# A change to a kernel

A Trainium2 kernel in Tile. Each change is traced through the code before it is run; then its result is given, and at the end why.

## The inputs

From the reference program:

~~~python
D_MODEL = 1024
BATCH = 1
SEQ = 1024
DEPTH = 1
D_INNER = 2 * D_MODEL
D_ATTN = D_INNER // 2
D_SSM = D_INNER - D_ATTN
SB_HEAD_DIM = 64
SB_HEADS = D_ATTN // SB_HEAD_DIM
SSM_HEAD_DIM = 64
SSM_HEADS = D_SSM // SSM_HEAD_DIM
SSM_GROUPS = 2
SSM_STATE = 128
CONV_WIDTH = 4
SSD_CHUNK = 128
Q_BLOCK = 128
NORM_EPS = 1e-6
D_XBC = D_SSM + 2 * SSM_GROUPS * SSM_STATE
D_PROJ = 4 * D_ATTN + D_XBC + SSM_HEADS + D_SSM
DT_MIN = 1e-3
DT_MAX = 1e-1
kernel_name = "hybrid_stickbreak_ssd_layer"
_drawn_inputs = setup_inputs
def setup_inputs(seed: int = 0) -> dict:
    key = jax.random.key(seed)
    ks = jax.random.split(key, 16)
    f = jnp.float32
    nrm = jax.random.normal
    x = nrm(ks[0], (BATCH, SEQ, D_MODEL), f)
    c = nrm(ks[1], (BATCH, D_MODEL), f)
    w_ada = nrm(ks[2], (DEPTH, D_MODEL, 3 * D_MODEL), f) * D_MODEL ** -0.5
    b_ada = 0.02 * nrm(ks[3], (DEPTH, 3 * D_MODEL), f)
    norm_in_gain = 1.0 + 0.1 * nrm(ks[4], (DEPTH, D_MODEL), f)
    w_in = nrm(ks[5], (DEPTH, D_MODEL, D_PROJ), f) * D_MODEL ** -0.5
    conv_w = nrm(ks[6], (DEPTH, CONV_WIDTH, D_XBC), f) * CONV_WIDTH ** -0.5
    conv_b = 0.02 * nrm(ks[7], (DEPTH, D_XBC), f)
    dt0 = jnp.exp(jax.random.uniform(ks[8], (DEPTH, SSM_HEADS), f, math.log(DT_MIN), math.log(DT_MAX)))
    dt_bias = dt0 + jnp.log(-jnp.expm1(-dt0))
    a_log = jnp.log(jax.random.uniform(ks[9], (DEPTH, SSM_HEADS), f, 1.0, 16.0))
    d_skip = 1.0 + 0.1 * nrm(ks[10], (DEPTH, SSM_HEADS), f)
    sb_norm_gain = 1.0 + 0.1 * nrm(ks[11], (DEPTH, D_ATTN), f)
    ssm_norm_gain = 1.0 + 0.1 * nrm(ks[12], (DEPTH, D_SSM), f)
    w_out = nrm(ks[13], (DEPTH, D_INNER, D_MODEL), f) * D_INNER ** -0.5
    norm_f_gain = 1.0 + 0.1 * nrm(ks[14], (D_MODEL,), f)
    return {"x": x, "c": c, "w_ada": w_ada, "b_ada": b_ada, "norm_in_gain": norm_in_gain,
            "w_in": w_in, "conv_w": conv_w, "conv_b": conv_b, "dt_bias": dt_bias,
            "a_log": a_log, "d_skip": d_skip, "sb_norm_gain": sb_norm_gain,
            "ssm_norm_gain": ssm_norm_gain, "w_out": w_out, "norm_f_gain": norm_f_gain}
def setup_inputs(seed=0):
    import zlib
    import numpy as np
    out = dict(_drawn_inputs(seed))
    spreads = {}
    factors = {'conv_b': 7.982, 'd_skip': 4.35}
    for name, (base, spread) in spreads.items():
        noise = np.random.default_rng([zlib.crc32(name.encode()), seed]).standard_normal(out[name].shape)
        drawn = base * np.exp(spread * noise) if base else spread * noise
        out[name] = jnp.asarray(drawn.astype(out[name].dtype))
    for name, factor in factors.items():
        out[name] = (out[name] * factor).astype(out[name].dtype)
    return out
~~~

## The kernel

This version passes the check below. Lines that stand in the diff are not repeated here, as marked.

~~~python
from contextlib import ExitStack
import concourse.bass as bass
import concourse.tile as tile
from concourse import mybir
from concourse.masks import make_identity
from concourse._compat import with_exitstack
F32 = mybir.dt.float32
F32R = mybir.dt.float32r
AF = mybir.ActivationFunctionType
ALU = mybir.AluOpType
AX = mybir.AxisListType
P = 128
S = 1024
D = 1024
KT = 8
TB = 8
HALF = 512
DP = 6672
EPS = 1e-6
C_Q, C_K, C_V, C_Z, C_XBC, C_DT, C_ZS = 0, 1024, 2048, 3072, 4096, 5632, 5648
@with_exitstack
def hybrid_layer_kernel(
    ctx: ExitStack,
    tc: tile.TileContext,
    x: bass.AP,
    c: bass.AP,
    w_ada: bass.AP,
    b_ada: bass.AP,
    norm_in_gain: bass.AP,
    w_in: bass.AP,
    conv_w: bass.AP,
    conv_b: bass.AP,
    dt_bias: bass.AP,
    a_log: bass.AP,
    d_skip: bass.AP,
    sb_norm_gain: bass.AP,
    ssm_norm_gain: bass.AP,
    w_out: bass.AP,
    norm_f_gain: bass.AP,
    out: bass.AP,
):
    nc = tc.nc
    V, A, G, T, SP = nc.vector, nc.scalar, nc.gpsimd, nc.tensor, nc.sync
    cp = ctx.enter_context(tc.tile_pool(name="cp", bufs=1))
    hp = ctx.enter_context(tc.tile_pool(name="hp", bufs=1))
    wp = ctx.enter_context(tc.tile_pool(name="wp", bufs=2))
    sp = ctx.enter_context(tc.tile_pool(name="sp", bufs=2))
    dr = ctx.enter_context(tc.tile_pool(name="dr", bufs=1, space=bass.MemoryType.DRAM))
    pj = ctx.enter_context(tc.tile_pool(name="pj", bufs=3, space=bass.MemoryType.PSUM))
    pz = ctx.enter_context(tc.tile_pool(name="pz", bufs=2, space=bass.MemoryType.PSUM))
    pt = ctx.enter_context(tc.tile_pool(name="pt", bufs=2, space=bass.MemoryType.PSUM))
    pv = ctx.enter_context(tc.tile_pool(name="pv", bufs=1, space=bass.MemoryType.PSUM))
    uid = [0]
    def mk(pool, tag, shape, dtype=F32, bufs=None):
        uid[0] += 1
        kw = {} if bufs is None else {"bufs": bufs}
        return pool.tile(shape, dtype, tag=tag, name=f"{tag}_{uid[0]}", **kw)
    def const(name, shape, dtype=F32):
        return cp.tile(shape, dtype, tag=name, name=name)
    def big(dtype=F32):
# ... lines 61 to 79 stand in the diff
    A.dma_start(rows[8:24, :], b_ada[:, 0:2048].rearrange("o (k p) -> (o k) p", p=P))
    A.dma_start(rows[24:32, :], norm_in_gain.rearrange("o (k p) -> (o k) p", p=P))
    A.dma_start(rows[32:80, :], conv_w.rearrange("o t (k p) -> (o t k) p", p=P))
    A.dma_start(rows[80:92, :], conv_b.rearrange("o (k p) -> (o k) p", p=P))
    A.dma_start(rows[92:100, :], sb_norm_gain.rearrange("o (k p) -> (o k) p", p=P))
    A.dma_start(rows[100:108, :], ssm_norm_gain.rearrange("o (k p) -> (o k) p", p=P))
    dsk = const("dsk", [8, 2])
    A.dma_start(dsk, d_skip.rearrange("o (k e) -> (o k) e", e=2))
    dsk_rows = const("dsk_rows", [8, P])
    V.tensor_copy(dsk_rows.rearrange("k (e r) -> k e r", e=2),
                  dsk.unsqueeze(2).broadcast_to([8, 2, 64]))
    dtb = const("dtb", [P, 16])
# ... lines 92 to 97 stand in the diff
    V.tensor_copy(cols, pr[:, :P])
    pr = bank(pv, "pv")
    T.transpose(pr[:, :8], dsk_rows, ident[0:8, 0:8])
    dcol = const("dcol", [P, 8])
    V.tensor_copy(dcol, pr[:, :8])
    cw = const("cw", [P, 60])
    V.tensor_scalar_mul(cw, cols[:, 32:92], 0.5)
    cact = const("cact", [P, 8])
    A.activation(cact, cols[:, 0:8], AF.Tanh, scale=0.5)
    V.scalar_tensor_tensor(cact, cact, 1.0, cols[:, 0:8], op0=ALU.add, op1=ALU.mult)
    V.tensor_scalar_mul(cact, cact, 0.5)
# ... lines 109 to 114 stand in the diff
    for i in range(TB):
# ... lines 116 to 121 stand in the diff
        A.activation(rstd[:, i:i + 1], ssq[:, i:i + 1], AF.Sqrt, scale=1.0 / D, bias=eps_t[:, 0:1])
        V.reciprocal(rstd[:, i:i + 1], rstd[:, i:i + 1])
# ... lines 124 to 138 stand in the diff
        V.tensor_scalar(gsc[:, k:k + 1], gsc[:, k:k + 1], 1.0, cols[:, 24 + k:25 + k],
                        op0=ALU.add, op1=ALU.mult)
        hh = hp.tile([P, S], F32R, tag=f"hh{k}", name=f"hh{k}")
        hl = hp.tile([P, S], F32R, tag=f"hl{k}", name=f"hl{k}")
        hf = mk(sp, "at", [P, S], bufs=2)
        for hb in range(2):
            ptt = bank(pt, "pt")
            for q in range(4):
                i = hb * 4 + q
                T.transpose(ptt[:, q * P:(q + 1) * P], xt[i][:, k * P:(k + 1) * P], ident)
# ... lines 149 to 212 stand in the diff
    den = tmp3[:, 1, :]
    V.tensor_scalar_add(den, ex, 2.0)
    V.reciprocal(den, den)
    V.tensor_tensor(ex, ex, den, op=ALU.mult)
    usq = den
    V.tensor_tensor(usq, ex, ex, op=ALU.mult)
    ser = tmp3[:, 2, :]
    NT = 10
    V.tensor_scalar(ser, usq, 1.0 / (2 * NT + 1), 1.0 / (2 * NT - 1), op0=ALU.mult, op1=ALU.add)
    for n in range(NT - 2, -1, -1):
        V.tensor_tensor(ser, ser, usq, op=ALU.mult)
        V.tensor_scalar_add(ser, ser, 1.0 / (2 * n + 1))
    V.tensor_tensor(ser, ser, ex, op=ALU.mult)
    dt_t = const("dt_t", [P, TB, 16])
# ... lines 227 to 233 stand in the diff
    T.matmul(pr[:, 0:P], tri, ldf, start=True, stop=True)
    T.matmul(pr[:, P:2 * P], trigt, ldf, start=True, stop=True)
    T.matmul(pr[:, 2 * P:3 * P], ldf, tri, start=True, stop=True)
    acum = const("acum", [P, TB, 16])
    V.tensor_copy(acum.rearrange("p i h -> p (i h)"), pr[:, 0:P])
    dte = const("dte", [P, TB, 16])
    A.activation(dte.rearrange("p i h -> p (i h)"), pr[:, P:2 * P], AF.Exp)
    acT = mk(sp, "cbm", [P, 2, P], bufs=2)[:, 0, :]
# ... lines 242 to 273 stand in the diff
            ts_ = slice(ch * P, (ch + 1) * P)
            abc = mk(sp, "be", [P, 8, P], bufs=3)
            r0 = ch * 16 + 8 * g
            A.dma_start(abc, acT_d[r0:r0 + 8, :].unsqueeze(0).broadcast_to([P, 8, P]))
            m = mk(sp, "at", [P, 8, P], bufs=2)
            for h in range(8):
                V.tensor_scalar(m[:, h, :], abc[:, h, :], acum[:, ch, 8 * g + h:8 * g + h + 1], 0.0,
                                op0=ALU.subtract, op1=ALU.min)
            A.activation(m, m, AF.Exp)
            A.activation(abc, abc, AF.Exp)
            cd = mk(sp, "cd", [P, 8], bufs=2)
            V.tensor_copy(cd, abc[:, :, P - 1])
            pc = bank(pt, "pt")
            T.matmul(pc[:, 0:P], Bt[:, ts_], Ct[:, ts_], start=True, stop=True)
            T.transpose(pc[:, P:2 * P], Bt[:, ts_], ident)
            cbm = mk(sp, "cbm", [P, 2, P], bufs=2)
            V.tensor_tensor(cbm[:, 0, :], pc[:, 0:P], tri, op=ALU.mult)
            V.tensor_copy(cbm[:, 1, :], pc[:, P:2 * P])
            V.tensor_tensor(m, m, cbm[:, 0:1, :].broadcast_to([P, 8, P]), op=ALU.mult)
            px = bank(pt, "pt")
            for j in range(4):
                T.transpose(px[:, j * P:(j + 1) * P], xs[4 * g + j][:, ts_], ident)
            xd = mk(sp, "yo", [P, 2, 8, 64], bufs=2)
            V.tensor_tensor(xd[:, 0], px.rearrange("p (h r) -> p h r", r=64),
                            dt_t[:, ch, hs].unsqueeze(2).broadcast_to([P, 8, 64]), op=ALU.mult)
            py = bank(pz, "pz")
            if ch > 0:
                G.tensor_tensor(abc, abc, Ct[:, ts_].unsqueeze(1).broadcast_to([P, 8, P]), op=ALU.mult)
            for j in range(4):
                for e in range(2):
                    h = 2 * j + e
                    po = py[64 * e:64 * e + 64, j * P:(j + 1) * P]
                    T.matmul(po, xd[:, 0, h, :], m[:, h, :], start=True, stop=(ch == 0))
                if ch > 0:
                    for e in range(2):
                        h = 2 * j + e
                        po = py[64 * e:64 * e + 64, j * P:(j + 1) * P]
                        T.matmul(po, st[:, h, :], abc[:, h, :], start=False, stop=True)
            for j in range(4):
                jj = 4 * g + j
                V.scalar_tensor_tensor(xs[jj][:, ts_], xs[jj][:, ts_], dcol[:, jj:jj + 1],
                                       py[:, j * P:(j + 1) * P], op0=ALU.mult, op1=ALU.add)
            if ch < TB - 1:
                G.tensor_tensor(xd[:, 1], xd[:, 0],
                                dte[:, ch, hs].unsqueeze(2).broadcast_to([P, 8, 64]), op=ALU.mult)
                pst = bank(pv, "pv")
                T.matmul(pst, cbm[:, 1, :], xd[:, 1].rearrange("p h r -> p (h r)"), start=True, stop=True)
                nst = mk(sp, "st", [P, 8, 64], bufs=2)
                psv = pst.rearrange("p (h r) -> p h r", r=64)
                if ch == 0:
                    V.tensor_copy(nst, psv)
                else:
# ... lines 326 to 333 stand in the diff
            A.activation(th[:, sl], ps[b], AF.Tanh, scale=0.5)
            V.scalar_tensor_tensor(th[:, sl], th[:, sl], 1.0, ps[b], op0=ALU.add, op1=ALU.mult)
        V.tensor_tensor(xs[j], xs[j], th, op=ALU.mult)
        SP.dma_start(u_d[j], xs[j])
        if j == 0:
            A.activation(sq_s, xs[j], AF.Square)
        else:
# ... lines 341 to 350 stand in the diff
            T.matmul(pr_[:, i:i + 1], sq[:, i * P:(i + 1) * P], ones[:, 0:1], start=True, stop=True)
        r = const(name, [P, TB])
# ... lines 353 to 369 stand in the diff
            sl = slice(b * HALF, (b + 1) * HALF)
            for e in range(2):
                lo, hi = 64 * e, 64 * e + 64
                ol, oh = 64 * (1 - e), 64 * (1 - e) + 64
# ... lines 374 to 380 stand in the diff
        for b in range(2):
            sl = slice(b * HALF, (b + 1) * HALF)
            for e in range(2):
# ... lines 384 to 440 stand in the diff
            else:
                sq = mk(sp, "th", [P, S], bufs=1)
                A.activation(sq[:, sl], pav, AF.Square)
# ... lines 444 to 490 stand in the diff
            for n, (y, w) in enumerate(((yh, w_h[k]), (yh, w_l[k]), (yl, w_h[k]))):
# ... lines 492 to 526 stand in the diff
        A.activation(sq, r, AF.Square, accum_out=fs[:, i:i + 1])
        A.activation(fs[:, i:i + 1], fs[:, i:i + 1], AF.Sqrt, scale=1.0 / D, bias=eps_t[:, 0:1])
        V.reciprocal(fs[:, i:i + 1], fs[:, i:i + 1])
        V.scalar_tensor_tensor(r, r, fs[:, i:i + 1], gf_b, op0=ALU.mult, op1=ALU.mult)
        SP.dma_start(out[0, i * P:(i + 1) * P, :], r)
_INS = ["x", "c", "w_ada", "b_ada", "norm_in_gain", "w_in", "conv_w", "conv_b", "dt_bias", "a_log",
        "d_skip", "sb_norm_gain", "ssm_norm_gain", "w_out", "norm_f_gain"]
_OUTS = [((1, S, D), "float32")]
def kernel(**inputs):
    import numpy as _np
    import concourse.bacc as _bacc
    import concourse.tile as _tile
    from concourse import mybir as _mybir
    from concourse.bass_utils import run_bass_kernel_spmd as _run
    nc = _bacc.Bacc("TRN2", target_bir_lowering=False, num_devices=1)
    arrays, args = {}, []
    for name in _INS:
        a = _np.ascontiguousarray(inputs[name])
        arrays[f"in_{name}_dram"] = a
        args.append(nc.dram_tensor(f"in_{name}_dram", a.shape, _mybir.dt.from_np(a.dtype), kind="ExternalInput").ap())
    for i, (shape, dtype) in enumerate(_OUTS):
        dt = _mybir.dt.from_np(_np.dtype(dtype))
        args.append(nc.dram_tensor(f"out_{i}_dram", shape, dt, kind="ExternalOutput").ap())
    with _tile.TileContext(nc) as tc:
        hybrid_layer_kernel(tc, *args)
    r = _run(nc, [arrays], core_ids=[0])
    got = tuple(r.results[0][f"out_{i}_dram"] for i in range(len(_OUTS)))
    return got[0]
~~~

## The check

Each version is built for the chip and then run in the instruction-level simulator with its race detector on. The run must end, and the outputs must be finite and agree with the reference within bounds. A version can fail by a data race, a semaphore race, a deadlock, NaN or inf, wrong values, a read of memory that it has not written, or a refusal by the build. The simulator fills memory that was never written with NaN and refuses most reads of bytes that still belong to an earlier tile. Tile gives a tile its slot at its first write; tiles of one tag take their slots in the order in which the code first writes them, while other ready work may be reordered; a deadlock over slots is found when the kernel is built.

## Change 1, to the kernel above

~~~diff
--- before.py
+++ after.py
@@ -61,19 +61,6 @@
         return mk(sp, "big", [P, S], dtype, bufs=8)
     def bank(pool, tag):
         return mk(pool, tag, [P, HALF])
-    ident = const("ident", [P, P])
-    make_identity(nc, ident)
-    ones = const("ones", [P, P])
-    G.memset(ones, 1.0)
-    tri = const("tri", [P, P])
-    G.affine_select(out=tri, in_=ones, compare_op=ALU.is_ge, fill=0.0, base=0,
-                    pattern=[[1, P]], channel_multiplier=-1)
-    trigt = const("trigt", [P, P])
-    G.affine_select(out=trigt, in_=ones, compare_op=ALU.is_gt, fill=0.0, base=0,
-                    pattern=[[-1, P]], channel_multiplier=1)
-    eps_t = const("eps_t", [P, 2])
-    G.memset(eps_t[:, 0:1], EPS)
-    G.memset(eps_t[:, 1:2], 4.0 * EPS)
     rows = mk(sp, "cbm", [P, 2, P], bufs=2)[:, 0, :]
     G.memset(rows, 0.0)
     A.dma_start(rows[0:8, :], c.rearrange("o (k p) -> (o k) p", p=P))
@@ -92,6 +79,19 @@
     A.dma_start(dtb, dt_bias.broadcast_to([P, 16]))
     alog = const("alog", [P, 16])
     A.dma_start(alog, a_log.broadcast_to([P, 16]))
+    ident = const("ident", [P, P])
+    make_identity(nc, ident)
+    ones = const("ones", [P, P])
+    G.memset(ones, 1.0)
+    tri = const("tri", [P, P])
+    G.affine_select(out=tri, in_=ones, compare_op=ALU.is_ge, fill=0.0, base=0,
+                    pattern=[[1, P]], channel_multiplier=-1)
+    trigt = mk(sp, "yo", [P, S], bufs=2)[:, 0:P]
+    G.affine_select(out=trigt, in_=ones, compare_op=ALU.is_gt, fill=0.0, base=0,
+                    pattern=[[-1, P]], channel_multiplier=1)
+    eps_t = const("eps_t", [P, 2])
+    G.memset(eps_t[:, 0:1], EPS)
+    G.memset(eps_t[:, 1:2], 4.0 * EPS)
     pr = bank(pv, "pv")
     T.transpose(pr[:, :P], rows, ident)
     cols = const("cols", [P, P])
@@ -109,6 +109,84 @@
     aneg = const("aneg", [P, 16])
     A.activation(aneg, alog, AF.Exp)
     V.tensor_scalar_mul(aneg, aneg, -1.0)
+    def run(gen):
+        for _ in gen:
+            pass
+    def chain(*gens):
+        for g_ in gens:
+            yield from g_
+    def weave(*parts):
+        live = [[g_, tot, 0.0] for g_, tot in parts]
+        while live:
+            it = min(live, key=lambda z: z[2] / z[1])
+            try:
+                it[2] += next(it[0])
+            except StopIteration:
+                live.remove(it)
+    h_hi, h_lo = [None] * KT, [None] * KT
+    def split_w(raw, hi_ap, lo_ap):
+        A.copy(hi_ap, raw)
+        G.tensor_tensor(lo_ap, raw, hi_ap.bitcast(F32), op=ALU.subtract)
+    def wtile(dtype, tag):
+        return mk(wp, tag, [P, S], dtype)
+    def load_f(col):
+        raw = wtile(F32, "raw")
+        SP.dma_start(raw[:, :KT * P].rearrange("p (k f) -> p k f", f=P),
+                     w_in[0][:, col:col + P].rearrange("(k p) f -> p k f", p=P))
+        return raw
+    def split_f(raw):
+        n = KT * P
+        whi, wlo = wtile(F32R, "whi"), wtile(F32R, "wlo")
+        split_w(raw[:, :n], whi[:, :n], wlo[:, :n])
+        return whi, wlo
+    def mm_f(ps, whi, wlo, k):
+        ws = slice(k * P, (k + 1) * P)
+        for n, (w, h) in enumerate(((whi, h_hi[k]), (whi, h_lo[k]), (wlo, h_hi[k]))):
+            for b in range(2):
+                T.matmul(ps[b], w[:, ws], h[:, b * HALF:(b + 1) * HALF],
+                         start=(k == 0 and n == 0), stop=(k == KT - 1 and n == 2))
+    def inproj_f(col, res):
+        whi, wlo = split_f(load_f(col))
+        ps = [bank(pj, "pj"), bank(pj, "pj")]
+        for k in range(KT):
+            mm_f(ps, whi, wlo, k)
+            yield 1.3
+        res.append(ps)
+    def inproj_v(vc, with_dt, v_tiles, dt_raw):
+        n = 272 if with_dt else 256
+        wts = {}
+        for k0, k1 in (((0, 3), (3, 6), (6, 8)) if with_dt else ((0, 4), (4, 8))):
+            nk = k1 - k0
+            if k0 < 6:
+                raw, whi, wlo = wtile(F32, "raw"), wtile(F32R, "whi"), wtile(F32R, "wlo")
+            else:
+                raw = mk(sp, "th", [P, S], bufs=1)
+                whi, wlo = mk(sp, "yo", [P, S], F32R, bufs=2), mk(sp, "yo", [P, S], F32R, bufs=2)
+            rv = raw[:, :nk * n].rearrange("p (k f) -> p k f", f=n)
+            rs = slice(k0 * P, k1 * P)
+            SP.dma_start(rv[:, :, :256], w_in[0][rs, C_V + vc * 256:C_V + (vc + 1) * 256]
+                         .rearrange("(k p) f -> p k f", p=P))
+            if with_dt:
+                SP.dma_start(rv[:, :, 256:272], w_in[0][rs, C_DT:C_DT + 16]
+                             .rearrange("(k p) f -> p k f", p=P))
+            split_w(raw[:, :nk * n], whi[:, :nk * n], wlo[:, :nk * n])
+            for k in range(k0, k1):
+                wts[k] = (whi, wlo, slice((k - k0) * n, (k - k0 + 1) * n))
+        for i in range(TB):
+            ps = bank(pj, "pj")
+            ts_ = slice(i * P, (i + 1) * P)
+            for k in range(KT):
+                whi, wlo, ws = wts[k]
+                T.matmul(ps[:, :n], h_hi[k][:, ts_], whi[:, ws], start=(k == 0), stop=False)
+                T.matmul(ps[:, :n], h_hi[k][:, ts_], wlo[:, ws], start=False, stop=False)
+                T.matmul(ps[:, :n], h_lo[k][:, ts_], whi[:, ws], start=False, stop=(k == KT - 1))
+            for j in range(2):
+                A.copy(v_tiles[j][:, i * P:(i + 1) * P], ps[:, j * P:(j + 1) * P])
+            if with_dt:
+                V.tensor_tensor(dt_raw[:, i, :], ps[:, 256:272], dtb, op=ALU.add)
+            yield 2.6
+    def v_alloc():
+        return [mk(sp, "v", [P, S], bufs=3) for _ in range(2)]
     xt = []
     ssq = const("ssq", [P, TB])
     rstd = const("rstd", [P, TB])
@@ -116,6 +194,25 @@
         t = big()
         SP.dma_start(t, x[0, i * P:(i + 1) * P, :])
         xt.append(t)
+    def aw_tile(k, s):
+        n = 2 * k + s
+        if n < 8:
+            tag = f"h{'hl'[s]}{7 - k}"
+            return hp.tile([P, KT, P], F32, tag=tag, name=f"aw{n}")
+        tag, bufs = (("bc", 4), ("be", 3), ("bc", 4), ("be", 3), ("bc", 4), ("be", 3), ("bc", 4), ("v", 3))[n - 8]
+        return mk(sp, tag, [P, KT, P], bufs=bufs)
+    aws = []
+    first = []
+    for k in range(KT):
+        pair = []
+        for s in range(2):
+            aw = aw_tile(k, s)
+            SP.dma_start(aw, w_ada[0][:, s * D + k * P:s * D + (k + 1) * P]
+                         .rearrange("(k p) f -> p k f", p=P))
+            pair.append(aw)
+        aws.append(pair)
+        if k < 2:
+            first.append(load_f(C_XBC + (10 if k == 0 else 8) * P))
     for i in range(TB):
         junk = mk(sp, "om", [P, 1028], bufs=2)
         A.activation(junk[:, :S], xt[i], AF.Square, accum_out=ssq[:, i:i + 1])
@@ -124,15 +221,14 @@
         V.tensor_scalar_mul(xt[i], xt[i], rstd[:, i:i + 1])
     shc = const("shc", [P, 8])
     gsc = const("gsc", [P, 8])
-    h_hi, h_lo = [], []
+    first = [split_f(r_) for r_ in first]
+    ps_c = [bank(pj, "pj"), bank(pj, "pj")]
+    ps_b = [bank(pj, "pj"), bank(pz, "pz")]
     for k in range(KT):
         pa = bank(pv, "pv")
         for s in range(2):
-            aw = mk(sp, "be", [P, KT, P], bufs=3)
-            SP.dma_start(aw, w_ada[0][:, s * D + k * P:s * D + (k + 1) * P]
-                         .rearrange("(k p) f -> p k f", p=P))
             for kk in range(KT):
-                T.matmul(pa[:, s:s + 1], aw[:, kk, :], cact[:, kk:kk + 1],
+                T.matmul(pa[:, s:s + 1], aws[k][s][:, kk, :], cact[:, kk:kk + 1],
                          start=(kk == 0), stop=(kk == KT - 1))
         V.tensor_tensor(shc[:, k:k + 1], pa[:, 0:1], cols[:, 8 + k:9 + k], op=ALU.add)
         V.tensor_tensor(gsc[:, k:k + 1], pa[:, 1:2], cols[:, 16 + k:17 + k], op=ALU.add)
@@ -149,64 +245,50 @@
             sl = slice(hb * HALF, (hb + 1) * HALF)
             A.activation(hf[:, sl], ptt, AF.Identity, scale=gsc[:, k:k + 1], bias=shc[:, k:k + 1])
         V.tensor_copy(hh, hf)
-        (V if k % 2 else G).tensor_tensor(hl, hf, hh.bitcast(F32), op=ALU.subtract)
-        h_hi.append(hh)
-        h_lo.append(hl)
-    def split_w(raw, hi_ap, lo_ap):
-        A.copy(hi_ap, raw)
-        G.tensor_tensor(lo_ap, raw, hi_ap.bitcast(F32), op=ALU.subtract)
-    def wtile(dtype, tag):
-        return mk(wp, tag, [P, 1088], dtype)
-    def inproj_f(col):
-        raw, whi, wlo = wtile(F32, "raw"), wtile(F32R, "whi"), wtile(F32R, "wlo")
-        n = KT * P
-        SP.dma_start(raw[:, :n].rearrange("p (k f) -> p k f", f=P),
-                     w_in[0][:, col:col + P].rearrange("(k p) f -> p k f", p=P))
-        split_w(raw[:, :n], whi[:, :n], wlo[:, :n])
-        ps = [bank(pj, "pj"), bank(pj, "pj")]
-        for k in range(KT):
-            ws = slice(k * P, (k + 1) * P)
-            for w, hs in ((whi, (h_hi[k], h_lo[k])), (wlo, (h_hi[k],))):
-                for hi_i, h in enumerate(hs):
-                    for b in range(2):
-                        T.matmul(ps[b], w[:, ws], h[:, b * HALF:(b + 1) * HALF],
-                                 start=(k == 0 and w is whi and hi_i == 0),
-                                 stop=(k == KT - 1 and w is wlo))
-        return ps
-    def inproj_v(vc, with_dt, v_tiles, dt_raw):
-        n = 272 if with_dt else 256
-        wts = []
-        for kh in range(2):
-            raw, whi, wlo = wtile(F32, "raw"), wtile(F32R, "whi"), wtile(F32R, "wlo")
-            rv = raw[:, :4 * n].rearrange("p (k f) -> p k f", f=n)
-            rs = slice(kh * HALF, (kh + 1) * HALF)
-            SP.dma_start(rv[:, :, :256], w_in[0][rs, C_V + vc * 256:C_V + (vc + 1) * 256]
-                         .rearrange("(k p) f -> p k f", p=P))
-            if with_dt:
-                SP.dma_start(rv[:, :, 256:272], w_in[0][rs, C_DT:C_DT + 16]
-                             .rearrange("(k p) f -> p k f", p=P))
-            split_w(raw[:, :4 * n], whi[:, :4 * n], wlo[:, :4 * n])
-            wts.append((whi, wlo))
-        for i in range(TB):
-            ps = bank(pj, "pj")
-            ts_ = slice(i * P, (i + 1) * P)
-            for k in range(KT):
-                whi, wlo = wts[k // 4]
-                ws = slice((k % 4) * n, (k % 4 + 1) * n)
-                T.matmul(ps[:, :n], h_hi[k][:, ts_], whi[:, ws], start=(k == 0), stop=False)
-                T.matmul(ps[:, :n], h_hi[k][:, ts_], wlo[:, ws], start=False, stop=False)
-                T.matmul(ps[:, :n], h_lo[k][:, ts_], whi[:, ws], start=False, stop=(k == KT - 1))
-            for j in range(2):
-                A.copy(v_tiles[j][:, i * P:(i + 1) * P], ps[:, j * P:(j + 1) * P])
-            if with_dt:
-                V.tensor_tensor(dt_raw[:, i, :], ps[:, 256:272], dtb, op=ALU.add)
-    def v_alloc():
-        return [mk(sp, "v", [P, S], bufs=3) for _ in range(2)]
+        V.tensor_tensor(hl, hf, hh.bitcast(F32), op=ALU.subtract)
+        h_hi[k], h_lo[k] = hh, hl
+        mm_f(ps_c, *first[0], k)
+        mm_f(ps_b, *first[1], k)
+    def conv_post(j, ps, dst):
+        u = mk(sp, "om", [P, 1028], bufs=2)
+        G.memset(u[:, 0:3], 0.0)
+        for b in range(2):
+            A.copy(u[:, 3 + b * HALF:3 + (b + 1) * HALF], ps[b])
+        V.tensor_scalar(dst, u[:, 3:3 + S], cw[:, 36 + j:37 + j], cw[:, 48 + j:49 + j],
+                        op0=ALU.mult, op1=ALU.add)
+        for tap in range(2, -1, -1):
+            V.scalar_tensor_tensor(dst, u[:, tap:tap + S], cw[:, 12 * tap + j:12 * tap + j + 1],
+                                   dst, op0=ALU.mult, op1=ALU.add)
+        th = mk(sp, "th", [P, S], bufs=1)
+        A.activation(th, dst, AF.Tanh)
+        V.scalar_tensor_tensor(dst, th, 1.0, dst, op0=ALU.add, op1=ALU.mult)
+    def conv_tile(j, dst):
+        res = []
+        yield from inproj_f(C_XBC + j * P, res)
+        conv_post(j, res[0], dst)
+    u_d = dr.tile([KT, P, S], F32, tag="u_d", name="u_d")
+    y_d = dr.tile([KT, P, S], F32, tag="y_d", name="y_d")
+    sq_s = mk(sp, "sq", [P, S], bufs=2)
+    xs = [None] * 8
+    Cg, Bg = [None, None], [None, None]
+    Cg[0] = mk(sp, "bc", [P, S], bufs=4)
+    Bg[0] = mk(sp, "bc", [P, S], bufs=4)
+    conv_post(10, ps_c, Cg[0])
+    conv_post(8, ps_b, Bg[0])
     v_cur = v_alloc()
-    dt_raw = const("dt_raw", [P, TB, 16])
-    inproj_v(0, True, v_cur, dt_raw)
+    tmp3 = mk(sp, "st", [P, 4, P], bufs=2)
+    dt_raw = tmp3[:, 3, :].rearrange("p (i h) -> p i h", h=16)
+    run(inproj_v(0, True, v_cur, dt_raw))
+    def xs_tiles(js):
+        for j in js:
+            xs[j] = big()
+            yield from conv_tile(j, xs[j])
+    def bc_tiles(g):
+        Cg[g] = mk(sp, "bc", [P, S], bufs=4)
+        yield from conv_tile(10 + g, Cg[g])
+        Bg[g] = mk(sp, "bc", [P, S], bufs=4)
+        yield from conv_tile(8 + g, Bg[g])
     dt_f = dt_raw.rearrange("p i h -> p (i h)")
-    tmp3 = mk(sp, "st", [P, 4, P], bufs=2)
     ex = tmp3[:, 0, :]
     V.scalar_tensor_tensor(ex, dt_f, -1.0, dt_f, op0=ALU.mult, op1=ALU.min)
     A.activation(ex, ex, AF.Exp)
@@ -227,7 +309,7 @@
     dt_tf = dt_t.rearrange("p i h -> p (i h)")
     V.tensor_scalar(dt_tf, dt_f, 0.0, None, op0=ALU.max)
     V.scalar_tensor_tensor(dt_tf, ser, 2.0, dt_tf, op0=ALU.mult, op1=ALU.add)
-    ld = const("ld", [P, TB, 16])
+    ld = tmp3[:, 1, :].rearrange("p (i h) -> p i h", h=16)
     ldf = ld.rearrange("p i h -> p (i h)")
     V.tensor_tensor(ld, dt_t, aneg.unsqueeze(1).broadcast_to([P, TB, 16]), op=ALU.mult)
     pr = bank(pt, "pt")
@@ -242,32 +324,9 @@
     V.tensor_copy(acT, pr[:, 2 * P:3 * P])
     acT_d = dr.tile([P, P], F32, tag="acT_d", name="acT_d")
     A.dma_start(acT_d, acT)
-    def conv_tile(j, dst):
-        ps = inproj_f(C_XBC + j * P)
-        u = mk(sp, "om", [P, 1028], bufs=2)
-        G.memset(u[:, 0:3], 0.0)
-        for b in range(2):
-            A.copy(u[:, 3 + b * HALF:3 + (b + 1) * HALF], ps[b])
-        V.tensor_scalar(dst, u[:, 3:3 + S], cw[:, 36 + j:37 + j], cw[:, 48 + j:49 + j],
-                        op0=ALU.mult, op1=ALU.add)
-        for tap in range(2, -1, -1):
-            V.scalar_tensor_tensor(dst, u[:, tap:tap + S], cw[:, 12 * tap + j:12 * tap + j + 1],
-                                   dst, op0=ALU.mult, op1=ALU.add)
-        th = mk(sp, "th", [P, S], bufs=1)
-        A.activation(th, dst, AF.Tanh)
-        V.scalar_tensor_tensor(dst, th, 1.0, dst, op0=ALU.add, op1=ALU.mult)
-    u_d = dr.tile([KT, P, S], F32, tag="u_d", name="u_d")
-    y_d = dr.tile([KT, P, S], F32, tag="y_d", name="y_d")
-    sq_s = mk(sp, "sq", [P, S], bufs=1)
-    xs = [None] * 8
+    run(xs_tiles(range(0, 4)))
     def ssd_group(g):
-        Ct = mk(sp, "bc", [P, S], bufs=4)
-        Bt = mk(sp, "bc", [P, S], bufs=4)
-        conv_tile(10 + g, Ct)
-        conv_tile(8 + g, Bt)
-        for j in range(4 * g, 4 * g + 4):
-            xs[j] = big()
-            conv_tile(j, xs[j])
+        Ct, Bt = Cg[g], Bg[g]
         st = None
         hs = slice(8 * g, 8 * g + 8)
         for ch in range(TB):
@@ -326,8 +385,11 @@
                     V.tensor_tensor(nst, st, cd.unsqueeze(2).broadcast_to([P, 8, 64]), op=ALU.mult)
                     V.tensor_tensor(nst, nst, psv, op=ALU.add)
                 st = nst
+            yield 3.4
     def gate_ssm(j):
-        ps = inproj_f(C_ZS + j * P)
+        res = []
+        yield from inproj_f(C_ZS + j * P, res)
+        ps = res[0]
         th = mk(sp, "th", [P, S], bufs=1)
         for b in range(2):
             sl = slice(b * HALF, (b + 1) * HALF)
@@ -341,10 +403,6 @@
             sq = mk(sp, "om", [P, 1028], bufs=2)
             A.activation(sq[:, :S], xs[j], AF.Square)
             G.tensor_tensor(sq_s, sq_s, sq[:, :S], op=ALU.add)
-    ssd_group(0)
-    ssd_group(1)
-    for j in range(8):
-        gate_ssm(j)
     def row_rstd(sq, eps_i, name):
         pr_ = bank(pt, "pt")
         for i in range(TB):
@@ -353,17 +411,18 @@
         A.activation(r, pr_[:, 0:TB], AF.Sqrt, scale=1.0 / D, bias=eps_t[:, eps_i:eps_i + 1])
         V.reciprocal(r, r)
         return r
-    r_s = row_rstd(sq_s, 1, "r_s")
-    sq_a = mk(sp, "sq", [P, S], bufs=1)
+    sq_a_box = []
     def chunks(w):
         if w <= 512:
             return [(0, max(w, 256))]
         if w == 640:
             return [(0, 384), (384, 256)]
         return [(0, 512), (512, w - 512)] if w != 768 else [(0, 512), (512, 256)]
-    def attn_pair(p, v_t):
+    def qkz(p, box):
         qs, k1 = [None, None], [None, None]
-        ps = inproj_f(C_Q + p * P)
+        res = []
+        yield from inproj_f(C_Q + p * P, res)
+        ps = res.pop()
         for e in range(2):
             qs[e] = big(F32R)
         for b in range(2):
@@ -374,7 +433,8 @@
                 A.copy(qs[e][lo:hi, sl], ps[b][lo:hi, :])
                 V.tensor_tensor(qs[e][ol:oh, sl], ps[b][lo:hi, :], qs[e][lo:hi, sl].bitcast(F32),
                                 op=ALU.subtract)
-        ps = inproj_f(C_K + p * P)
+        yield from inproj_f(C_K + p * P, res)
+        ps = res.pop()
         k2 = mk(sp, "bc", [P, S], F32R, bufs=4)
         for e in range(2):
             k1[e] = big(F32R)
@@ -384,57 +444,70 @@
                 lo, hi = 64 * e, 64 * e + 64
                 ol, oh = 64 * (1 - e), 64 * (1 - e) + 64
                 A.copy(k1[e][lo:hi, sl], ps[b][lo:hi, :])
-                A.copy(k1[e][ol:oh, sl], ps[b][lo:hi, :])
+                V.tensor_copy(k1[e][ol:oh, sl], ps[b][lo:hi, :])
                 V.tensor_tensor(k2[lo:hi, sl], ps[b][lo:hi, :], k1[e][lo:hi, sl].bitcast(F32),
                                 op=ALU.subtract)
-        ps = inproj_f(C_Z + p * P)
+        yield from inproj_f(C_Z + p * P, res)
+        ps = res.pop()
         zg = mk(sp, "bc", [P, S], bufs=4)
         for b in range(2):
             sl = slice(b * HALF, (b + 1) * HALF)
             A.activation(zg[:, sl], ps[b], AF.Tanh, scale=0.5)
             V.scalar_tensor_tensor(zg[:, sl], zg[:, sl], 1.0, ps[b], op0=ALU.add, op1=ALU.mult)
         V.tensor_scalar(zg, zg, cols[:, 92 + p:93 + p], 0.5, op0=ALU.mult, op1=ALU.mult)
+        box[p] = (qs, k1, k2, zg)
+    def attn_block(pav, qs, k1, k2, v_t, i, q):
+        W = (i + 1) * P
+        ats = []
+        for e in range(2):
+            lo, hi = 64 * e, 64 * e + 64
+            be = mk(sp, "be", [P, S], bufs=3)
+            om = mk(sp, "om", [P, 1028], bufs=2)
+            G.memset(om[:, W:W + 1], 1.0)
+            for (c0, cw_) in chunks(W):
+                pzt = bank(pz, "pz")
+                T.matmul(pzt[:, :cw_], qs[e][:, i * P:(i + 1) * P], k1[e][:, c0:c0 + cw_],
+                         start=True, stop=False)
+                T.matmul(pzt[:, :cw_], qs[e][lo:hi, i * P:(i + 1) * P], k2[lo:hi, c0:c0 + cw_],
+                         start=False, stop=True)
+                use = min(cw_, W - c0)
+                A.activation(be[:, c0:c0 + use], pzt[:, :use], AF.Sigmoid, scale=0.125)
+                A.activation(om[:, c0:c0 + use], pzt[:, :use], AF.Sigmoid, scale=-0.125)
+            G.affine_select(out=be[:, W - P:W], in_=be[:, W - P:W], compare_op=ALU.is_gt,
+                            fill=0.0, base=0, pattern=[[-1, P]], channel_multiplier=1)
+            G.affine_select(out=om[:, W - P:W], in_=om[:, W - P:W], compare_op=ALU.is_gt,
+                            fill=1.0, base=0, pattern=[[-1, P]], channel_multiplier=1)
+            omr = om[:, 0:W][:, ::-1]
+            V.tensor_tensor_scan(omr, omr, omr, 1.0, op0=ALU.mult, op1=ALU.bypass)
+            V.tensor_tensor(be[:, :W], be[:, :W], om[:, 1:W + 1], op=ALU.mult)
+            at = mk(sp, "at", [P, S], bufs=2)
+            for j0 in range(0, i + 1, 4):
+                j1 = min(i + 1, j0 + 4)
+                ptt = bank(pt, "pt")
+                for j in range(j0, j1):
+                    T.transpose(ptt[:, (j - j0) * P:(j - j0 + 1) * P], be[:, j * P:(j + 1) * P], ident)
+                if e == 0:
+                    A.copy(at[:, j0 * P:j1 * P], ptt[:, :(j1 - j0) * P])
+                else:
+                    V.tensor_copy(at[:, j0 * P:j1 * P], ptt[:, :(j1 - j0) * P])
+            ats.append(at)
+            yield 0.35 * (i + 1)
+        for j in range(i + 1):
+            for e in range(2):
+                T.matmul(pav[64 * e:64 * e + 64, q * P:(q + 1) * P],
+                         v_t[:, j * P + 64 * e:j * P + 64 * e + 64],
+                         ats[e][:, j * P:(j + 1) * P], start=(j == 0), stop=(j == i))
+        yield 0.001
+    def attn(p, box, v_t):
+        qs, k1, k2, zg = box.pop(p)
         yo = mk(sp, "yo", [P, S], bufs=2)
-        for hb in range(2):
+        if p == 0:
+            sq_a_box.append(mk(sp, "sq", [P, S], bufs=2))
+        sq_a = sq_a_box[0]
+        for hb in (1, 0):
             pav = bank(pv, "pv")
-            for q in range(4):
-                i = 4 * hb + q
-                W = (i + 1) * P
-                ats = []
-                for e in range(2):
-                    lo, hi = 64 * e, 64 * e + 64
-                    be = mk(sp, "be", [P, S], bufs=3)
-                    om = mk(sp, "om", [P, 1028], bufs=2)
-                    G.memset(om[:, W:W + 1], 1.0)
-                    for (c0, cw_) in chunks(W):
-                        pzt = bank(pz, "pz")
-                        T.matmul(pzt[:, :cw_], qs[e][:, i * P:(i + 1) * P], k1[e][:, c0:c0 + cw_],
-                                 start=True, stop=False)
-                        T.matmul(pzt[:, :cw_], qs[e][lo:hi, i * P:(i + 1) * P], k2[lo:hi, c0:c0 + cw_],
-                                 start=False, stop=True)
-                        use = min(cw_, W - c0)
-                        A.activation(be[:, c0:c0 + use], pzt[:, :use], AF.Sigmoid, scale=0.125)
-                        A.activation(om[:, c0:c0 + use], pzt[:, :use], AF.Sigmoid, scale=-0.125)
-                    G.affine_select(out=be[:, W - P:W], in_=be[:, W - P:W], compare_op=ALU.is_gt,
-                                    fill=0.0, base=0, pattern=[[-1, P]], channel_multiplier=1)
-                    G.affine_select(out=om[:, W - P:W], in_=om[:, W - P:W], compare_op=ALU.is_gt,
-                                    fill=1.0, base=0, pattern=[[-1, P]], channel_multiplier=1)
-                    omr = om[:, 0:W][:, ::-1]
-                    V.tensor_tensor_scan(omr, omr, omr, 1.0, op0=ALU.mult, op1=ALU.bypass)
-                    V.tensor_tensor(be[:, :W], be[:, :W], om[:, 1:W + 1], op=ALU.mult)
-                    at = mk(sp, "at", [P, S], bufs=2)
-                    for j0 in range(0, i + 1, 4):
-                        j1 = min(i + 1, j0 + 4)
-                        ptt = bank(pt, "pt")
-                        for j in range(j0, j1):
-                            T.transpose(ptt[:, (j - j0) * P:(j - j0 + 1) * P], be[:, j * P:(j + 1) * P], ident)
-                        A.copy(at[:, j0 * P:j1 * P], ptt[:, :(j1 - j0) * P])
-                    ats.append(at)
-                for j in range(i + 1):
-                    for e in range(2):
-                        T.matmul(pav[64 * e:64 * e + 64, q * P:(q + 1) * P],
-                                 v_t[:, j * P + 64 * e:j * P + 64 * e + 64],
-                                 ats[e][:, j * P:(j + 1) * P], start=(j == 0), stop=(j == i))
+            for q in (3, 2, 1, 0):
+                yield from attn_block(pav, qs, k1, k2, v_t, 4 * hb + q, q)
             sl = slice(hb * HALF, (hb + 1) * HALF)
             if p == 0:
                 A.activation(sq_a[:, sl], pav, AF.Square)
@@ -444,47 +517,46 @@
                 G.tensor_tensor(sq_a[:, sl], sq_a[:, sl], sq[:, sl], op=ALU.add)
             V.tensor_tensor(yo[:, sl], pav, zg[:, sl], op=ALU.mult)
         SP.dma_start(y_d[p], yo)
-    for p in range(8):
-        if p % 2 == 0 and p > 0:
-            v_cur = v_alloc()
-            inproj_v(p // 2, False, v_cur, None)
-        attn_pair(p, v_cur[p % 2])
-    gate_b = mk(sp, "v", [P, S], bufs=3)
-    gf_b = mk(sp, "v", [P, S], bufs=3)
-    SP.dma_start(gf_b, norm_f_gain.unsqueeze(0).broadcast_to([P, D]))
-    SP.dma_start(gate_b, b_ada[:, 2048:3072].broadcast_to([P, D]))
-    gacc = mk(sp, "th", [P, S], bufs=1)
-    for k in range(KT):
-        gw = mk(sp, "yo", [P, S], bufs=2)
-        SP.dma_start(gw, w_ada[0][k * P:(k + 1) * P, 2048:3072])
-        if k == 0:
-            V.tensor_scalar_mul(gacc, gw, cact[:, 0:1])
-        else:
-            V.scalar_tensor_tensor(gacc, gw, cact[:, k:k + 1], gacc, op0=ALU.mult, op1=ALU.add)
-    for b in range(2):
-        sl = slice(b * HALF, (b + 1) * HALF)
-        pg = bank(pt, "pt")
-        T.matmul(pg, ones, gacc[:, sl], start=True, stop=True)
-        V.tensor_tensor(gate_b[:, sl], pg, gate_b[:, sl], op=ALU.add)
-    r_a = row_rstd(sq_a, 0, "r_a")
-    t2_d = dr.tile([TB, P, D], F32, tag="t2_d", name="t2_d")
+    row = {}
+    def gate_row():
+        gate_b = mk(sp, "v", [P, S], bufs=3)
+        for k in range(KT):
+            gw = wtile(F32, "raw")
+            SP.dma_start(gw[:, :D], w_ada[0][k * P:(k + 1) * P, 2048:3072])
+            if k == 0:
+                V.tensor_scalar_mul(gate_b, gw[:, :D], cact[:, 0:1])
+            else:
+                V.scalar_tensor_tensor(gate_b, gw[:, :D], cact[:, k:k + 1], gate_b,
+                                       op0=ALU.mult, op1=ALU.add)
+            yield 0.3
+        gw = wtile(F32, "raw")
+        SP.dma_start(gw[0:1, :D], b_ada[:, 2048:3072])
+        V.tensor_tensor(gate_b[0:1, :], gate_b[0:1, :], gw[0:1, :D], op=ALU.add)
+        for b in range(2):
+            sl = slice(b * HALF, (b + 1) * HALF)
+            pg = bank(pj, "pj")
+            T.matmul(pg, ones, gate_b[:, sl], start=True, stop=True)
+            V.tensor_copy(gate_b[:, sl], pg)
+        yield 1.7
+        row["gate"] = gate_b
     def load_wout(base, hi_t, lo_t):
         for k in range(KT):
             raw = wtile(F32, "raw")
             SP.dma_start(raw[:, :D], w_out[0][base + k * P:base + (k + 1) * P, :])
-            split_w(raw[:, :D], hi_t[k], lo_t[k])
+            A.copy(hi_t[k], raw[:, :D])
+            (G if k % 2 else V).tensor_tensor(lo_t[k], raw[:, :D], hi_t[k].bitcast(F32), op=ALU.subtract)
     def load_y(src, i, gain):
-        yr = mk(sp, "be", [P, KT, P], bufs=3)
+        yr = mk(sp, "at", [P, KT, P], bufs=2) if gain is None else mk(sp, "big", [P, KT, P], bufs=8)
         SP.dma_start(yr, src[:, :, i * P:(i + 1) * P].rearrange("k p t -> p k t"))
         if gain is not None:
-            V.tensor_tensor(yr, yr, cols[:, gain:gain + 8].unsqueeze(2).broadcast_to([P, KT, P]), op=ALU.mult)
-        yh = mk(sp, "om", [P, 1028], F32R, bufs=2)[:, :S]
-        yl = mk(sp, "at", [P, S], F32R, bufs=2)
+            G.tensor_tensor(yr, yr, cols[:, gain:gain + 8].unsqueeze(2).broadcast_to([P, KT, P]), op=ALU.mult)
+        yh = wtile(F32R, "whi")[:, :S]
+        yl = wtile(F32R, "wlo")[:, :S]
         yf = yr.rearrange("p k t -> p (k t)")
         A.copy(yh, yf)
         V.tensor_tensor(yl, yf, yh.bitcast(F32), op=ALU.subtract)
         return yh, yl
-    def outproj(yh, yl, w_h, w_l):
+    def outproj(yh, yl, w_h, w_l, res):
         ps = [bank(pj, "pj"), bank(pj, "pj")]
         for k in range(KT):
             ks = slice(k * P, (k + 1) * P)
@@ -492,35 +564,66 @@
                 for b in range(2):
                     T.matmul(ps[b], y[:, ks], w[:, b * HALF:(b + 1) * HALF],
                              start=(k == 0 and n == 0), stop=(k == KT - 1 and n == 2))
-        return ps
-    wo_h = [hp.tile([P, S], F32R, tag=f"hh{k}", name=f"woh{k}") for k in range(KT)]
-    wo_l = [hp.tile([P, S], F32R, tag=f"hl{k}", name=f"wol{k}") for k in range(KT)]
-    load_wout(1024, wo_h, wo_l)
-    for i in range(TB):
-        yh, yl = load_y(u_d, i, 100)
-        ps = outproj(yh, yl, wo_h, wo_l)
-        xr = mk(sp, "bc", [P, S], bufs=4)
-        SP.dma_start(xr, x[0, i * P:(i + 1) * P, :])
-        t2 = mk(sp, "yo", [P, S], bufs=2)
-        for b in range(2):
-            sl = slice(b * HALF, (b + 1) * HALF)
-            V.scalar_tensor_tensor(t2[:, sl], ps[b], r_s[:, i:i + 1], gate_b[:, sl],
-                                   op0=ALU.mult, op1=ALU.mult)
-        G.tensor_tensor(t2, t2, xr, op=ALU.add)
-        SP.dma_start(t2_d[i], t2)
-    wa_h = [hp.tile([P, S], F32R, tag=f"hh{k}", name=f"wah{k}") for k in range(KT)]
-    wa_l = [hp.tile([P, S], F32R, tag=f"hl{k}", name=f"wal{k}") for k in range(KT)]
+            yield 1.3
+        res.append(ps)
+    t2_d = dr.tile([TB, P, D], F32, tag="t2_d", name="t2_d")
+    def out_ssm():
+        wo_h = [hp.tile([P, S], F32R, tag=f"hh{k}", name=f"woh{k}") for k in range(KT)]
+        wo_l = [hp.tile([P, S], F32R, tag=f"hl{k}", name=f"wol{k}") for k in range(KT)]
+        load_wout(1024, wo_h, wo_l)
+        for i in range(TB):
+            yh, yl = load_y(u_d, i, 100)
+            res = []
+            yield from outproj(yh, yl, wo_h, wo_l, res)
+            ps = res[0]
+            t2 = mk(sp, "bc", [P, S], bufs=4)
+            SP.dma_start(t2, x[0, i * P:(i + 1) * P, :])
+            t3 = mk(sp, "th", [P, S], bufs=1)
+            for b in range(2):
+                sl = slice(b * HALF, (b + 1) * HALF)
+                V.scalar_tensor_tensor(t3[:, sl], ps[b], r_s[:, i:i + 1], row["gate"][:, sl],
+                                       op0=ALU.mult, op1=ALU.mult)
+            G.tensor_tensor(t2, t2, t3, op=ALU.add)
+            SP.dma_start(t2_d[i], t2)
+    weave((ssd_group(0), 27.0), (chain(bc_tiles(1), xs_tiles(range(4, 8))), 62.0))
+    box = {}
+    weave((ssd_group(1), 27.0), (chain(*[gate_ssm(j) for j in range(4)], qkz(0, box)), 73.0))
+    weave((attn(0, box, v_cur[0]), 25.0), (chain(*[gate_ssm(j) for j in range(4, 8)], qkz(1, box)), 73.0))
+    r_s = row_rstd(sq_s, 1, "r_s")
+    for p in range(1, 8):
+        v_here = v_cur[p % 2]
+        parts = []
+        if p % 2 == 1 and p < 7:
+            v_cur = v_alloc()
+            parts.append(inproj_v((p + 1) // 2, False, v_cur, None))
+        if p < 7:
+            parts.append(qkz(p + 1, box))
+            tot = 31.0 * (1 + 0.66 * (len(parts) - 1))
+            if p == 6:
+                parts.append(gate_row())
+                tot += 4.0
+            weave((attn(p, box, v_here), 25.0), (chain(*parts), tot))
+        else:
+            weave((attn(p, box, v_here), 25.0), (out_ssm(), 83.0))
+    r_a = row_rstd(sq_a_box[0], 0, "r_a")
+    gf_b = mk(sp, "v", [P, S], bufs=3)
+    SP.dma_start(gf_b, norm_f_gain.unsqueeze(0).broadcast_to([P, D]))
+    slots = [("big", 8)] * 8 + [("bc", 4)] * 4 + [("be", 3)] * 3 + [("v", 3)]
+    wa = [mk(sp, t_, [P, S], F32R, bufs=n_) for t_, n_ in slots]
+    wa_h, wa_l = wa[0::2], wa[1::2]
     load_wout(0, wa_h, wa_l)
     fs = const("fs", [P, TB])
     for i in range(TB):
         yh, yl = load_y(y_d, i, None)
-        ps = outproj(yh, yl, wa_h, wa_l)
-        t2 = mk(sp, "bc", [P, S], bufs=4)
+        res = []
+        run(outproj(yh, yl, wa_h, wa_l, res))
+        ps = res[0]
+        t2 = mk(sp, "om", [P, 1028], bufs=2)[:, :S]
         SP.dma_start(t2, t2_d[i])
         r = mk(sp, "yo", [P, S], bufs=2)
         for b in range(2):
             sl = slice(b * HALF, (b + 1) * HALF)
-            V.scalar_tensor_tensor(r[:, sl], ps[b], r_a[:, i:i + 1], gate_b[:, sl],
+            V.scalar_tensor_tensor(r[:, sl], ps[b], r_a[:, i:i + 1], row["gate"][:, sl],
                                    op0=ALU.mult, op1=ALU.mult)
         V.tensor_tensor(r, r, t2, op=ALU.add)
         sq = mk(sp, "th", [P, S], bufs=1)
~~~

### Trace

1. Hunks in order.
- H1/H2: constants move below the small DMAs; `trigt` becomes a view of a "yo" tile (bufs=2).
- H3: generator helpers; `wtile` shrinks to [P,1024]; `inproj_v` with dt splits k as 3/3/2, the last part in "th" and two "yo" tiles.
- H4: sixteen `aw` tiles prefetched into hh/hl 7..4, "bc", "be", "v"; two "raw" loads.
- H5: `ps_c` (pj, pj), `ps_b` (pj, pz) accumulate inside the k loop.
- H6: `conv_post`; `Cg[0]`, `Bg[0]` in "bc"; `dt_raw` becomes `tmp3[:,3]`; "sq" gets bufs=2.
- H7: `ld` aliases `tmp3[:,1]`.
- H8 to H10: `ssd_group`, `gate_ssm` become generators.
- H11 to H13: `qkz`, `attn_block`, `attn`; reversed block order; two ScalarE copies go to VectorE.
- H14, H15: `gate_row`, `out_ssm`, weaving, `wa` in big/bc/be/v.

2. Tag "yo", two slots, in order of first write. Tile 1 is `trigt`, written by `G.affine_select(out=trigt, ...)` at the top. Its only printed reader is `T.matmul(pr[:, P:2 * P], trigt, ldf, ...)`. No printed line writes "yo" between there and `run(inproj_v(0, True, v_cur, dt_raw))`. That call loops over `((0, 3), (3, 6), (6, 8))`. On the trip k0=6 the test `k0 < 6` is false, so `whi, wlo = mk(sp, "yo", ...), mk(sp, "yo", ...)` are tiles 2 and 3. `A.copy(hi_ap, raw)` writes tile 2 into the second slot. `G.tensor_tensor(lo_ap, ...)` writes tile 3 and needs a slot.

3. Can either slot be released before tile 3 is written?
- Tile 2 (`whi`) is read by the subtract that writes tile 3, and by `T.matmul(ps[:, :n], h_hi[k][:, ts_], whi[:, ws], ...)` for k=6,7 on every i from 0 to 7. The reads for i=1..7 follow, in the code, the i=0 reads of `wlo`. Within i=0, k=6's `wlo` matmul accumulates into the same `ps` before `h_lo[6]`×`whi`. Its slot stays held.
- Tile 1 (`trigt`) is released after the matmul with `ldf`. `ldf` views `ld`, written from `dt_t`. `dt_t` is written from `dt_f` and `ser`, both derived from `dt_raw`. `dt_raw[:, i, :]` is written by `V.tensor_tensor(dt_raw[:, i, :], ps[:, 256:272], dtb, ...)`, after the group in `ps` that includes `T.matmul(ps[:, :n], h_hi[6][:, ts_], wlo[:, ws], ...)`.
- The cycle: write of tile 3 needs a "yo" slot, the slot needs the `trigt` matmul, which needs `ld`, `dt_t`, `dt_raw`, and `dt_raw` needs matmuls reading tile 3. Three tiles are live on two slots. No ordering of ready work removes a data dependence, so this holds on every schedule.

4. Does the smaller view change the count? `mk(sp, "yo", [P, S], bufs=2)[:, 0:P]` allocates a full tile and slices it; slots go by tile, so one of the two is taken whole. All three calls give `bufs=2`. The finding of step 3 stands.

5. Could an earlier refusal come first? Space, at 4 KiB per [P,1024] fp32 slot: hp 16×4=64; wp 3 tags×2×4=24; sp: big 32, bc 16, be 12, v 12, at 8, yo 8, sq 8, th 4, om 2×4112 B (about 8.06 with padding), cbm 2, st 4, cd small: about 114.1. Sum 202.1 KiB, before cp. Against the passing version: "sq" adds 4096 B; wp drops 6×(4352−4096)=1536 B; `trigt`, `dt_raw`, `ld` leave cp, 3×512=1536 B. Net +1024 B. Printed cp tiles in bytes: ident, ones, tri, dsk_rows, cols, acum, dte, dt_t at 512 each = 4096; cw 256; dtb, alog, aneg 192; eps_t, dsk, dcol, cact, ssq, rstd, shc, gsc, r_s, r_a, fs at 32 each = 352; total 4896. With 24+64 KiB = 90112 and sp = 106496 (104 KiB for big, bc, be, v, at, yo, sq, th) + 8256 + 2048 + 4096 + 64 = 120960: correction, those eight tags sum to 32+16+12+12+8+8+8+4 = 100 KiB = 102400, so sp = 116864. Grand total 90112+116864+4896 = 211872 B. The Trainium skill, "SBUF — State Buffer", gives about 208 KiB usable, 212992 B. It fits by about 1,000 B, with any scratch of `make_identity` not printed. PSUM pools are unchanged at 3+2+2+1 = 8 banks.

6. Widths in `inproj_v`: n=272, nk=3 gives 816 ≤ 1024; nk=2 gives 544; n=256, nk=4 gives 1024. In range. Slots of "whi"/"wlo": parts (0,3) and (3,6) take both, after `first[0]` and `first[1]` are released by the last `mm_f` at k=7, which depends on nothing later.

7. Prefetch of `aw`. n=0..7 gives k=0..3 the tags hh7/hl7, hh6/hl6, hh5/hl5, hh4/hl4. `hh4` is written on trip k=4, after `aws[3]` was read on trip 3; `hh7` waits only for trip 0. n=8..15: "bc" four times (n=8,10,12,14) of four slots, "be" three of three, "v" one. `Cg[0]`, `Bg[0]` come after the loop. The tile shape [P,8,128] is 4 KiB, equal to the tag size. Nothing blocks here.

8. PSUM in the k loop: `ps_c` and `ps_b[0]` hold all three "pj" slots, `ps_b[1]` one "pz"; the loop itself uses only "pv" and "pt". Each bank gets `start` at k=0,n=0 once. `conv_post` frees them before `inproj_v` asks for "pj". `pa` is as in the passing code in columns 0 and 1, each group finished before the next `start`, so no open group loses its bits.

9. "th" (one slot): `conv_post(8)` finishes reading its `th` before `raw = mk(sp, "th", ...)` is loaded; that raw is read by both halves of `split_w`, so it stays held behind the blocked subtract, as part of the same stall.

10. Aliases in `tmp3`: `dt_raw` uses row 3, `ex` row 0, `den`/`usq` row 1, `ser` row 2. `ld` overwrites row 1 after the last `usq` read in the series loop. The rearrange of `dt_raw` back to `p (i h)` is the same 128 contiguous elements. Values are intact.

11. Later places, briefly. First weave: `ssd_group(0)` uses be, at, cd, pt, pz, yo, pv, st, cbm; the partner uses raw, whi, wlo, pj, om, th, bc (tiles 3 and 4 of four) and big (xs 4..7, eight in all). Yields fall after each short-lived tile is consumed. Second weave: `qkz(0)` takes four "big" slots freed by `gate_ssm(0..3)`; `k2`, `zg` take the "bc" slots of group 0. In `attn_block`, `ats[0]` holds one "at" slot over a yield; the partners printed there do not use "at". `pav` groups use disjoint columns, each closed before the next `start`. At the end "v" holds `gate_b`, `gf_b` and `wa[15]`, three of three. New GpSimd operand `yr` is in SBUF. `V.tensor_copy(k1[e][ol:oh, sl], ps[b][lo:hi, :])` reads PSUM once and writes an F32R tile, a form `V.tensor_copy(hh, hf)` also has; whether the builder objects to the partition shift is not decided by printed lines.

12. Weighing. The "yo" cycle of steps 2 to 4 is certain on every schedule and is a slot deadlock, found when the kernel is built. A refusal for space is possible only if unprinted allocations exceed about 1 KiB, and an operand refusal is unsupported by the printed lines. Nothing later is reached. The forecast is a deadlock at the write of `wlo` for k=6,7 in the first `inproj_v`.

Verdict before the run: it deadlocks (chance of passing: 3 in 100).

### Result

The version deadlocked.

~~~text
DeadlockException: Deadlock detected!
Tile whi_102_949 (needed by I-951, InstTensorCopy from kernel.py::128) is waiting for a slot of tag 'whi' of pool 'wp' (bufs=2); all of that tag's slots are held by whi_82_660, whi_85_667.
Tile raw_117_1083 (needed by I-1084, InstDMACopy from kernel.py::134) is waiting for a slot of tag 'raw' of pool 'wp' (bufs=2); all of that tag's slots are held by raw_101_947, raw_109_1015.
Tile pj_93_764 (needed by I-765, InstMatmult from kernel.py::180) is waiting for a slot of tag 'pj' of pool 'pj' (bufs=3); all of that tag's slots are held by pj_90_680, pj_91_708, pj_92_736.
Tile om_122_1139 (needed by I-1140, InstMemset from kernel.py::254) is waiting for a slot of tag 'om' of pool 'sp' (bufs=2); all of that tag's slots are held by om_106_1003, om_114_1071.
Tile yo_89_675 (needed by I-679, InstTensorTensor from kernel.py::129) is waiting for a slot of tag 'yo' of pool 'sp' (bufs=2); all of that tag's slots are held by yo_2_107, yo_88_674.
If the tiles on a line above must be live at the same time, raise bufs= for their tag or give some of them another tag.
  line 653, in kernel: with _tile.TileContext(nc) as tc:
~~~

## Trying a fix

Step 3 found it. `yo_2_107` is `trigt` and `yo_88_674` is `whi` for k=6,7; `yo_89_675` is the `wlo` written by the subtract I-679. The `whi`, `raw`, `pj` and `om` lines follow from that stall. `trigt` needs a slot outside "yo"; "st" has one idle until `nst`, and costs no space.

~~~diff
--- before.py
+++ after.py
@@ -87,5 +87,5 @@
     G.affine_select(out=tri, in_=ones, compare_op=ALU.is_ge, fill=0.0, base=0,
                     pattern=[[1, P]], channel_multiplier=-1)
-    trigt = mk(sp, "yo", [P, S], bufs=2)[:, 0:P]
+    trigt = mk(sp, "st", [P, 4, P], bufs=2)[:, 0, :]
     G.affine_select(out=trigt, in_=ones, compare_op=ALU.is_gt, fill=0.0, base=0,
                     pattern=[[-1, P]], channel_multiplier=1)
~~~

"yo" then holds only `whi` and `wlo` until the first `inproj_v` ends. "st" holds `trigt` and `tmp3`, two of two; neither waits for the other's slot, and both are released by the matmuls with `ldf`, before `nst` first asks. The tile is 2 KiB, the size "st" already has, so the total stays. The remaining risk is a second fault in the weaving or the tight space count, which the deadlock may have hidden; the printed slot counts show none. Chance of passing: 84 in 100.

The patched version passed the check.

The run confirms that moving `trigt` to "st" removes the deadlock, and that the rest of change 1 passes with it; the patched version was not run on a chip. The patch cures the fault for the check. It gives up no part of the change: `trigt` still has no place of its own in `cp`. A `const` of 512 B would also fit by step 5's count, with about 450 B left for unprinted scratch.

## Why change 1 failed

The rule comes from the message: tiles of one tag that must be live together need as many slots, or another tag. `whi` is an input of the subtract that writes `wlo`, so its slot cannot come free first, and the last printed read of `trigt` needs data made through `wlo`. Before the change the same matmul was safe, because `trigt` was a `const` with its own tag and shared no slot with the tiles of `inproj_v`.

On a chip. The build stops while the instructions are being ordered, so no program exists and nothing reaches a chip.

The trace in hindsight. Steps 2 and 3 decided it. Step 5 first gives the eight large `sp` tags as 104 KiB (106496 B, sp = 120960), which is false; the step corrects this itself to 100 KiB. Its sum for `cp`, 4096+256+192+352 = 4896, holds, with `cw` (240 B) padded to 256. Its "about 114.1" and "202.1 KiB" agree with 116864 B and 206976 B.

Step 11 is false where it says that the `pav` groups use disjoint columns, each closed before the next `start`: for one q the groups e=0 and e=1 share columns and are open together. They are safe because they write partitions 0-63 and 64-127, and the Trainium skill, "PSUM — Partial Sum Buffer", states that groups in different quadrants of one bank are independent.

Step 11 is also false where it says that the yields fall after each short-lived tile is consumed: `inproj_f` yields after each `mm_f` while `whi`, `wlo` and both `ps` tiles are still live. This does no harm in the first weave, because `ssd_group` takes no tile of the tags "whi", "wlo" or "pj". Its `V.tensor_copy(hh, hf)` is no example of a PSUM read, since `hf` is in SBUF. A printed line of the passing version does shift partitions from PSUM into an F32R tile on VectorE: `V.tensor_tensor(qs[e][ol:oh, sl], ps[b][lo:hi, :], ...)`.

Step 9's "th" raw and step 10's aliases stand. The patched version keeps the same tiles apart from `trigt`, which takes a slot that "st" already had, so the space doubt and step 11's partition-shifted `V.tensor_copy` are settled for the build and simulator. The trace named no second fault, and the run showed none.

To carry over. When a long-lived tile is moved into a shared tag, list the tiles of that tag that are first written before its last read. Count against `bufs` those that must be live together with it; a tile that can be released before the next one is written takes no further slot. If a tile finds no slot free, check whether the release of every held slot depends on data produced through that waiting tile: if so, no reordering of ready work by Tile avoids the deadlock.
